# A change to a kernel

A Trainium2 kernel in Tile for eight cores. Each change is traced through the code before it is run; then its result is given, and at the end why.

## The inputs

From the reference program:

~~~python
D_MODEL = 1024
BATCH = 1
SEQ = 1024
DEPTH = 2
CTX_LEN = 256
GRID_W = 64
ROPE_BASE = 10000.0
Q_BLOCK = 128
EPS = 1e-6
D_MIX = D_MODEL
SSD_WIDTH = D_MIX // 2
SSD_HEAD_DIM = 64
SSD_HEADS = SSD_WIDTH // SSD_HEAD_DIM
SSD_GROUPS = 2
SSD_STATE = 128
SSD_CHUNK = 128
CONV_K = 5
XBC_DIM = SSD_WIDTH + 2 * SSD_GROUPS * SSD_STATE
GQA_WIDTH = D_MIX // 4
GQA_HEAD_DIM = 64
GQA_HEADS = GQA_WIDTH // GQA_HEAD_DIM
GQA_KV_HEADS = GQA_HEADS // 2
DIFF_WIDTH = D_MIX // 4
DIFF_V_DIM = 64
DIFF_HEADS = DIFF_WIDTH // DIFF_V_DIM
DIFF_QK_DIM = DIFF_V_DIM // 2
IN_SPLITS = (
    ("xbc", XBC_DIM), ("z", SSD_WIDTH), ("dt", 2 * SSD_HEADS),
    ("gq", GQA_HEADS * GQA_HEAD_DIM), ("gk", GQA_KV_HEADS * GQA_HEAD_DIM),
    ("gv", GQA_KV_HEADS * GQA_HEAD_DIM), ("gg", GQA_WIDTH),
    ("dq", 2 * DIFF_HEADS * DIFF_QK_DIM), ("dk", 2 * DIFF_HEADS * DIFF_QK_DIM),
    ("dv", DIFF_HEADS * DIFF_V_DIM), ("dg", DIFF_WIDTH),
)
IN_COLS = sum(s for _, s in IN_SPLITS)
~~~

The reference program's inputs, by name, type and shape, before any split over the cores:

~~~text
x: bfloat16 [1, 1024, 1024]
c: bfloat16 [1, 1024]
ctx: bfloat16 [1, 256, 1024]
c_ctx: bfloat16 [1024]
w_mod: bfloat16 [2, 1024, 3072]
b_mod: bfloat16 [2, 3072]
g_pre: bfloat16 [2, 1024]
g_post: bfloat16 [2, 1024]
w_in: bfloat16 [2, 1024, 3344]
conv_w: bfloat16 [2, 5, 1024]
conv_b: bfloat16 [2, 1024]
a_log_fwd: bfloat16 [2, 8]
a_log_bwd: bfloat16 [2, 8]
dt_bias_fwd: bfloat16 [2, 8]
dt_bias_bwd: bfloat16 [2, 8]
d_skip: bfloat16 [2, 8]
ssd_norm_g: bfloat16 [2, 512]
q_norm_g: bfloat16 [2, 64]
k_norm_g: bfloat16 [2, 64]
diff_lambda: bfloat16 [2, 4, 32]
diff_norm_g: bfloat16 [2, 64]
w_out: bfloat16 [2, 1024, 1024]
~~~

## The kernel

This version passes the check below. Parts that the changes do not touch are left out, as marked.

~~~python
# ... lines 1 to 3 stand in the diff
F32 = mybir.dt.float32
F16 = mybir.dt.float16
BF = mybir.dt.bfloat16
AF = mybir.ActivationFunctionType
OP = mybir.AluOpType
# ... lines 9 to 14 stand in the diff
        "x": (None, m, None),
        "ctx": (None, m, None),
        "w_mod": (None, None, m),
        "b_mod": (None, m),
    }
def _consts():
    i = np.arange(128)
    t, j = i % 32, i // 32
    le = (i[:, None] <= i[None, :]).astype(np.float32)
# ... lines 24 to 29 left out
    c16 = np.concatenate(
        [np.eye(128, dtype=np.float32), le, ge, gt, lt, np.ones((128, 128), np.float32), le * s, ge * s,
         le * blk, ge * blk, gt * blk, lt * blk, le * blk * s, ge * blk * s, bm4], 1).astype(np.float16)
    c32 = np.concatenate([np.eye(128, dtype=np.float32), (t[:, None] == t[None, :]).astype(np.float32), bm4], 1).astype(np.float32)
    n = np.arange(1024)
    rows, cols = n // 64, n % 64
    def ang(dim):
        q = dim // 4
        inv = (10000.0 ** (-np.arange(q, dtype=np.float32) / q)).astype(np.float32)
        return np.concatenate([rows[:, None] * inv, cols[:, None] * inv], 1).astype(np.float32)
    ag, ad = ang(64), ang(32)
# ... lines 41 to 106 stand in the diff
        stackA = cp.tile([122, 128], BF, name="stackA")
        early_loads()
        late_loads()
        def gate(t, dep):
            P.tensor_copy(t, dep)
        def load_w(l, gates, first=False):
            w = {}
            def ld(name, width, pieces, deps):
                t = cp.tile([128, 8 * width + min(width, 512)], BF, tag=name, name=name)
                tv = t[:, 0:8 * width].rearrange("p (k n) -> p k n", k=8)
                if name == "wzg":
                    w["wz"] = (t, tv, width)
                    w["wg"] = (t[:, 512:], tv[:, :, 512:], width)
# ... lines 120 to 137 stand in the diff
        def load_wo(l, dep):
# ... lines 139 to 145 stand in the diff
        id16 = cc(0)
        LE, GE, GT, LT, ONE, LES, GES = (cc(i) for i in range(1, 8))
        LEC, GEC, GTC, LTC, LECS, GECS = (cc(i) for i in range(8, 14))
        BM4 = cc(14, 4)
        id32, J4 = c32[:, 0:128], c32[:, 128:256]
        mhalf = cp.tile([128, 8], F32, name="mhalf")
        P.memset(mhalf[:], -0.5)
# ... lines 153 to 158 left out
        ps = psum()
# ... lines 160 to 171 left out
        def modulate(l):
            ps = psum()
            for t in range(3):
                for k in range(8):
                    T.matmul(ps[:, 4 * t:4 * t + 4], lhsT=wmt[:, l, k, 128 * t:128 * t + 128], rhs=s4[:, k, :], start=(k == 0), stop=(k == 7))
            m1 = sb([128, 3, 4], F32, "m1")
            V.tensor_copy(m1[:], ps[:, 0:12].rearrange("p (t f) -> p t f", f=4))
            ms = sb([128, 3, 2], F32, "modsend%d" % l)
            V.tensor_tensor(ms[:], m1[:, :, 0:2], m1[:, :, 2:4], OP.add)
            V.tensor_tensor(ms[:], ms[:], colB[:, 32 + 3 * l:35 + 3 * l].unsqueeze(2).to_broadcast([128, 3, 2]), OP.add)
# ... lines 182 to 191 stand in the diff
            A = cp.tile([128, 2, 8], F32, name="A%d" % l)
            B = cp.tile([128, 2, 8], F32, name="B%d" % l)
            mv = modall[l].rearrange("p m v -> p v m")
            gp = colB[:, 16 + 8 * l:24 + 8 * l].unsqueeze(1).to_broadcast([128, 2, 8])
            V.scalar_tensor_tensor(A[:], mv[:, :, 8:16], 1.0, gp, OP.add, OP.mult)
            V.tensor_copy(B[:], mv[:, :, 0:8])
            Am.append(A)
            Bm.append(B)
# ... lines 200 to 205 left out
        d0 = ms0[0:1, 0, 0:1]
# ... lines 207 to 212 left out
        gdram = [dp.tile([16, 128], F32, name="gdram%d" % l) for l in range(2)]
        Gc = cp.tile([128, 256], F32, name="Gc")
        Gl = []
        def load_G(l):
            mv = modall[l].rearrange("p m v -> p v m")
            gq = colA[:, 104 + 8 * l:112 + 8 * l].unsqueeze(1).to_broadcast([128, 2, 8])
            V.tensor_tensor(g32[:, l], mv[:, :, 16:24], gq, OP.mult)
            ps = psum()
# ... lines 221 to 234 stand in the diff
        vcs = cp.tile([128, 2, 65], F16, name="vcs")
        qaug = cp.tile([128, 5, 128], F16, name="qaug")
# ... lines 237 to 239 left out
        edges = cp.tile([128, 10, 64], F16, name="edges")
        vctx = cp.tile([128, 2, 6, 65], F16, name="vctx")
        V.memset(edges[:, 0:1, :], 0.0)
        V.memset(edges[:, 9:10, :], 0.0)
# ... lines 244 to 284 left out
        def build_diag(l):
            diag = cp.tile([128, 40, 128], BF, tag="diag", name="diag")
            cwb = cp.tile([128, 40], BF, tag="cwb", name="cwb")
            P.tensor_copy(cwb[:], colA[:, 40 * l:40 * l + 40])
            for a in range(0, 40, 20):
                P.affine_select(diag[:, a:a + 20, :], cwb[:, a:a + 20].unsqueeze(2).to_broadcast([128, 20, 128]), pattern=[[0, 20], [-1, 128]], compare_op=OP.is_equal, fill=0.0, base=0, channel_multiplier=1)
            return diag
        def norm1(l):
            junk = sb([128, 1024], F32, "big1")
            ss = sb([128, 2], F32, "ss")
            rs = sb([128, 2], F32, "rs")
# ... lines 296 to 312 left out
        def norm2(l, psu):
            u32 = sb([128, 8, 160], F32, "u32")
            uhi = sb([128, 8, 160], F16, "uhi")
            ulo = sb([128, 8, 160], F16, "ulo")
            for hf in range(2):
                for k in range(4):
                    kk = 4 * hf + k
# ... lines 320 to 328 left out
            for hf in range(2):
                for k in range(4):
                    kk = 4 * hf + k
# ... lines 332 to 336 left out
        for l in range(2):
            last = l == 1
# ... lines 339 to 341 left out
            u32, uhi, ulo = norm2(l, psu)
            def proj(ps, off, wn, c0, n, lo):
                tv = w[wn][1]
# ... lines 345 to 348 left out
            def projc(ps, off, wn, offs, n, lo):
                t, _, width = w[wn]
# ... lines 351 to 364 left out
            xbcT = sb([128, 8, 168], F16, "xbcT")
            for t0 in range(0, 8, 3):
                nt = min(3, 8 - t0)
                ps = pbig()
                for t in range(nt):
                    for k in range(8):
                        T.matmul(ps[:, 160 * t:160 * t + 160], lhsT=w["wx"][1][:, k, 128 * (t0 + t):128 * (t0 + t) + 128], rhs=uhi[:, k, :], start=(k == 0), stop=(k == 7))
                pv = ps[:, 0:160 * nt].rearrange("p (t n) -> p t n", n=160)
                S.activation(xbcT[:, t0:t0 + nt, 2:130], pv[:, :, 0:128], AF.Copy)
                V.tensor_copy(xbcT[:, t0:t0 + nt, 134:166], pv[:, :, 128:160])
                if t0 < 6:
                    P.tensor_tensor(ulo[:, 4 * (t0 // 3):4 * (t0 // 3) + 4], u32[:, 4 * (t0 // 3):4 * (t0 // 3) + 4], uhi[:, 4 * (t0 // 3):4 * (t0 // 3) + 4], OP.subtract)
# ... lines 377 to 386 stand in the diff
                diag = build_diag(0)
            psdt = psum()
            proj(psdt, 0, "wdt", 0, 16, False)
            t, _, width = w["wdt"]
# ... lines 391 to 414 left out
            def do_rope(E, src, n, d, tab, tg, out=None):
# ... lines 416 to 420 left out
                s0 = rope[:, tab + d:tab + d + hd].unsqueeze(1).to_broadcast([128, n, hd])
# ... lines 422 to 460 left out
            S.activation(ks2[:, :, 0:128], ps[:, 0:512].rearrange("p (s t) -> p s t", t=128), AF.Copy)
            V.tensor_copy(ks2[:, :, 128:160], ps[:, 512:640].rearrange("p (a b) -> p a b", b=32))
            ps = psum(F16)
            proj(psq, 256, "wqd", 0, 256, True)
            for i in range(3):
                T.transpose(ps[:, 128 * i:128 * i + 128], kaug[:, i, :], id16)
            S.activation(ks1[:, :, 0:128], ps[:, 0:256].rearrange("p (s t) -> p s t", t=128), AF.Copy)
            V.tensor_copy(ks1[:, :, 128:160], ps[:, 256:384].rearrange("p (a b) -> p a b", b=64)[:, :, 0:32])
            kr1 = cp.tile([128, 8, 2, 160], F16, tag="kr1", name="kr1")
# ... lines 470 to 481 stand in the diff
            V.tensor_tensor(dA[:, 0:16], dt[:, 0:16], nega[:, l], OP.mult)
            V.tensor_tensor(dA[:, 16:20], dt[:, 16:20], negac[:, l], OP.mult)
            dAx = sb([128, 4, 4], F16, "dAx")
            V.tensor_tensor(dAx[:], dA[:, 16:20].unsqueeze(1).to_broadcast([128, 4, 4]), BM4.unsqueeze(2).to_broadcast([128, 4, 4]), OP.mult)
            pse = psum()
            sp = [(0, GT, dA[:, 0:8]), (8, LT, dA[:, 8:16]), (16, LE, dA[:, 0:8]), (24, GE, dA[:, 8:16]), (32, ONE, dA[:, 0:16]),
                  (48, GTC, dA[:, 16:18]), (50, LTC, dA[:, 18:20]), (52, LEC, dA[:, 16:18]), (54, GEC, dA[:, 18:20]), (56, ONE, dAx[:].rearrange("p a b -> p (a b)"))]
            for o, m, r in sp:
                n = r.shape[1]
# ... lines 491 to 531 left out
            qn = normB(q3(psq[:, 0:256], 64), 4, r6q, rbc[:, 64 * l:64 * l + 64].unsqueeze(1).to_broadcast([128, 4, 64]), "q", V)
# ... lines 533 to 536 left out
            if not last:
                augq(P, qaug[:, 4:5], qnc[:, 0:1], 64)
                augq(P, daq[:, 8:10], qcv[:, 0:2], 32)
            daqv = daq[:].rearrange("p (t a) b -> p t (a b)", a=2)
# ... lines 541 to 557 stand in the diff
                S.activation(t_[:, 0:n], src, AF.Tanh, scale=0.5)
                V.scalar_tensor_tensor(out, t_[:, 0:n], 1.0, src, OP.add, OP.mult)
            def qtrans(dst, src, a, n):
                ps = psum(F16)
                for i in range(n):
                    T.transpose(ps[:, 128 * i:128 * i + 128], src(i), id16)
# ... lines 564 to 568 left out
            mx = sb([128, 12, 3], F32, "mx%d" % l)
            kcx = cp.tile([128, 6, 256], F16, tag="wv", name="kcx")
            def klat(ks):
                return kr1[:, :, ks, 0:128] if ks < 2 else kr2[:, :, ks - 2, 0:128]
# ... lines 573 to 577 left out
            def passA(*gr):
# ... lines 579 to 585 stand in the diff
                        else:
                            T.matmul(ps[:, 0:256], lhsT=qTA[rw, qs, :], rhs=kcx[rw, ks, :], start=True, stop=True)
                            V.tensor_reduce(mx[:, i, 2:3], ps[:, 0:256], AX.X, OP.max)
            osb = sb([128, 12, 65], F32, "osb")
# ... lines 590 to 596 stand in the diff
                    for i in gr:
# ... lines 598 to 622 left out
            snd = cp.tile([128, 8, 260], F32, tag="diag", name="snd1")
            uc = sb([128, 8, 164], F16, "uc")
            def conv(t0):
                nt = min(3, 8 - t0)
                ps = pbig()
                for t in range(nt):
                    row = 80 + 8 * l + t0 + t
# ... lines 630 to 633 left out
                tt = sb([128, 3, 164], F32, "convt")
                S.activation(tt[:, 0:nt], pv, AF.Tanh, scale=0.5)
                V.scalar_tensor_tensor(uc[:, t0:t0 + nt], tt[:, 0:nt], 1.0, pv, OP.add, OP.mult)
            ev = edges[:].rearrange("p r (t e) -> p r t e", e=8)
            left = ev[:, bass.ds(pid_v, 1)].rearrange("p a t e -> p (a t) e")
# ... lines 639 to 739 left out
            for d in range(2):
                xs = sb([128, 8, 64], F16, "xs%d" % d)
                V.tensor_tensor(xs[:], x3, dds[:, 8 * d:8 * d + 8].unsqueeze(2).to_broadcast([128, 8, 64]), OP.mult)
# ... lines 743 to 745 left out
                S.activation(snd[:, :, 64 * d:64 * d + 64], ps[:].rearrange("p (h d) -> p h d", d=64), AF.Copy)
            for d in range(2):
                ps = psum()
# ... lines 749 to 758 stand in the diff
            hist = cp.tile([128, 8, 256], F32, tag="wqd", name="hist")
            def hs(i, kd):
                return hist[:, i, 64 * kd:64 * kd + 64]
            def rc(i, kd):
                return rcv[:, i, 64 * kd:64 * kd + 64]
            def step(dst, src, i, kd):
                V.scalar_tensor_tensor(dst, src, rcv[:, i, 256 + kd:257 + kd], rc(i, kd), OP.mult, OP.add)
            def scan():
                step(hs(2, 2), rc(0, 2), 1, 2)
# ... lines 768 to 782 left out
            wo = load_wo(l, mx[0:1, 3, 0:1])
# ... lines 784 to 796 left out
            if not last:
                mxc = sb([128, 3], F32, "mxc")
# ... lines 799 to 805 stand in the diff
                    V.tensor_reduce(mxc[:, kd:kd + 1], ps[:, 0:256], AX.X, OP.max)
                V.tensor_scalar(qaug[:, 4, 64:65], mxc[:, 0:1], -1.0, None, OP.mult)
                V.tensor_scalar(daq[:, 8:10, 32], mxc[:, 1:3], -1.0, None, OP.mult)
            scan()
# ... lines 810 to 819 stand in the diff
                diag_next = build_diag(1)
            passV(4, 5)
            passS(8, 9)
            if l == 0:
                coef(1)
# ... lines 825 to 828 left out
            if not last:
# ... lines 830 to 836 stand in the diff
                    for t in range(2):
# ... lines 838 to 840 left out
                    S.activation(ptc[:, kd], ps[:, 0:256].rearrange("p (a b) -> p a b", a=2), AF.Exp, scale=(0.125 if kd == 0 else 32.0 ** -0.5))
# ... lines 842 to 855 left out
            ysb = sb([128, 512], F32, "ysb")
# ... lines 857 to 877 left out
                s4_ = sb([128, 4], F32, "ds" + tg)
# ... lines 879 to 885 left out
            def ssd_a(y, nh, off, eo, gate, cross, tg):
                for d in range(2):
                    t_ = sb([128, nh, 64], F32, "yo" + tg)
# ... lines 889 to 912 left out
            if not last:
# ... lines 914 to 918 left out
                for d in range(2):
                    for j in range(4):
                        T.matmul(ps[32 * j:32 * j + 32, 128 * d:128 * d + 128].rearrange("p (h d) -> p h d", d=64), lhsT=uc[:, 6 + j // 2, 132:164], rhs=r2[:, 2 * j:2 * j + 2, 128 + 64 * d:192 + 64 * d], start=True, stop=True, tile_position=(0, 32 * j))
                r1c = ssd_a(yscb[:], 2, [ps[:, 0:128], ps[:, 128:256]], 16, gcz[:, 0:128], True, "c")
# ... lines 923 to 929 stand in the diff
                        T.matmul(pso[n][:], lhsT=yT[:, c, 0:128], rhs=wo[:, c, 512 * n:512 * n + 512], start=(c == 0), stop=(c == 7))
            V.tensor_scalar(ytok[:, 0:4, :].rearrange("p a b -> p (a b)"), ysb[:], r1[:], None, OP.mult)
# ... lines 932 to 935 left out
            V.tensor_tensor(yT[:, 0:4, 0:128], pv[:, 0:4], sgc.unsqueeze(2).to_broadcast([128, 4, 128]), OP.mult)
# ... lines 937 to 945 left out
            jk = sb([128, 1024], F32, "big1")
# ... lines 947 to 952 left out
            td = sb([128, 1024], F32, "big2")
            if last:
                hallt = cp.tile([128, 8704], BF, tag="wx", name="hallt")
            for n in range(2):
                sl = slice(512 * n, 512 * n + 512)
                V.scalar_tensor_tensor(td[:, sl], pso[n][:], ro_[:], Gl[l][:, sl], OP.mult, OP.mult)
                if not last:
                    V.tensor_tensor(h[:, sl], h[:, sl], td[:, sl], OP.add)
                else:
# ... lines 962 to 972 stand in the diff
                V.tensor_scalar(ytc[:, 0, :], yscb[:], r1c[:], None, OP.mult)
                att_d2(ddc, r4c, 1, gcz[:, 192:256].unsqueeze(1), ytc[:, 1:2, 64:128])
                ps = psum(F16)
                T.transpose(ps[:, 0:128], ytc[:, 0, :], id16)
                V.tensor_tensor(yT[:, 0:4, 128:160], ps[:, 0:128].rearrange("p (a b) -> p a b", a=4), sgc.unsqueeze(2).to_broadcast([128, 4, 32]), OP.mult)
# ... lines 978 to 985 left out
                for c in range(8):
                    for j in range(4):
                        T.matmul(ps[32 * j:32 * j + 32, 0:256], lhsT=yT[:, c, 128:160], rhs=wo[:, c, 256 * j:256 * j + 256], start=(c == 0), stop=(c == 7), tile_position=(0, 32 * j))
                sc1 = sb([128, 1], F32, "sc1")
                S.activation(jk[:, 0:256], ps[:, 0:256], AF.Square, accum_out=sc1[:])
# ... lines 991 to 994 left out
                rstd(rc1[:], sc1[:], 1, 1.0 / 1024, EPS)
                tdc = sb([128, 256], F32, "tdc")
                V.scalar_tensor_tensor(tdc[:], ps[:, 0:256], rc1[:], Gc[:], OP.mult, OP.mult)
# ... lines 998 to 1002 stand in the diff
~~~

## The check

Each version is built for the chip and then run in the instruction-level simulator with its race detector on. The run must end, and the outputs must be finite and agree with the reference within bounds. A version can fail by a data race, a semaphore race, a deadlock, NaN or inf, wrong values, a read of memory that it has not written, or a refusal by the build. The simulator fills memory that was never written with NaN and refuses most reads of bytes that still belong to an earlier tile. Tile gives a tile its slot at its first write; tiles of one tag take their slots in the order in which the code first writes them, while other ready work may be reordered; a deadlock over slots is found when the kernel is built. The race detector takes semaphore waits and drains, with what follows from them, as order. Queue order serves between TensorE's matmuls and transposes, except in the row-tile case below; on another engine it does not order a compute instruction's write after an earlier compute instruction's read, whatever the distance. It also counts as data races, when nothing orders them, two engines on one PSUM bank and 32-partition quadrant, reads included; two matmuls from different row tiles of one tiling mode into one bank and quadrant; and two Pool instructions in which different Q7 cores both read or both write the same 16 partitions, the cores being counted from each operand's start partition. A wait on an engine's compute instruction covers its earlier compute instructions. Most reads of SBUF or PSUM bytes last written under another tensor's name are refused, padding included.

## Change 1, to the kernel above

~~~diff
--- before.py
+++ after.py
@@ -1,3 +1,6 @@
+import contextlib
+import heapq
+import itertools
 import numpy as np
 from concourse import mybir
 import concourse.bass as bass
@@ -9,6 +12,241 @@
 AX = mybir.AxisListType
 G8 = [list(range(8))]
 EPS = 1e-6
+SIZES = {'wx': 17408, 'wzg': 17408, 'kr2': 12288, 'diag': 10240, 'wqd': 9216, 'wv': 6912, 'vr': 6240, 'u32': 5120, 'kr1': 5120, 'r2': 4096, 'big1': 4096, 'big2': 4096, 'Gl': 4096, 'xbcT': 2688, 'rt1e': 2048, 'rt2e': 2048, 'u32b': 2048, 'ysb': 2048, 'th_a': 2048, 'th_b': 2048, 'convt': 1968, 'rt1k': 1024, 'sqq': 1024, 'qnq': 1024, 'xs0': 1024, 'xs1': 1024, 'dql': 1024, 'g32t': 512, 'cwb': 80}
+ESZ = {F32: 4, F16: 2, BF: 2}
+ISAP = bass.AP
+class Lazy:
+    def __init__(self, tile, proto, chain=()):
+        self.tile, self.proto, self.chain = tile, proto, chain
+    def _do(self, name, *a, **k):
+        return Lazy(self.tile, getattr(self.proto, name)(*a, **k), self.chain + ((name, a, k),))
+    def __getitem__(self, key):
+        return self._do("__getitem__", key)
+    def rearrange(self, *a, **k):
+        return self._do("rearrange", *a, **k)
+    def unsqueeze(self, *a):
+        return self._do("unsqueeze", *a)
+    def to_broadcast(self, *a):
+        return self._do("to_broadcast", *a)
+    @property
+    def shape(self):
+        return self.proto.shape
+    def resolve(self):
+        ap = self.tile.view()
+        for name, a, k in self.chain:
+            ap = getattr(ap, name)(*a, **k)
+        return ap
+class Dyn:
+    def __init__(self, cls, shape, dt):
+        self.cls, self.shape, self.dt, self.slot, self.left, self.uid = cls, shape, dt, None, 0, ("dyn", id(self))
+        self.idx = len(cls.keep)
+        cls.keep.append(self)
+    def view(self, slot=None):
+        ap = self.cls.phys[self.slot if slot is None else slot][:, :]
+        if self.dt != F32:
+            ap = ap.bitcast(self.dt)
+        return shaped(ap, self.shape)
+class DynClass:
+    def __init__(self, phys, window):
+        self.phys, self.free, self.keep, self.first, self.window = phys, list(range(len(phys))), [], 0, window
+    def admits(self, d):
+        while self.keep[self.first].slot is not None:
+            self.first += 1
+        return len(self.free) > 0 and (d.idx - self.first) <= self.window[min(len(self.free), len(self.window)) - 1]
+    def tile(self, shape, dt):
+        d = Dyn(self, shape, dt)
+        return Lazy(d, d.view(0))
+def shaped(ap, shape):
+    n = int(np.prod(shape[1:]))
+    ap = ap[0:shape[0], 0:n]
+    if len(shape) > 2:
+        nm = "abcde"[:len(shape) - 1]
+        ap = ap.rearrange("p (%s) -> p %s" % (" ".join(nm), " ".join(nm)), **{c: int(v) for c, v in zip(nm, shape[1:])})
+    return ap
+def is_ap(x):
+    return isinstance(x, (Lazy, ISAP))
+def box(x):
+    ap = x.proto if isinstance(x, Lazy) else x
+    key = x.tile.uid if isinstance(x, Lazy) else ap.name
+    sp = str(ap.space)
+    if "SB" not in sp and "PSUM" not in sp or ap.symbolic:
+        return key, 0, 1 << 30, 0, 1 << 40
+    row = ap.ap[0][0]
+    off = ap.offset % row if row else 0
+    p0 = ap.start_partition()
+    ext = sum((n - 1) * s for s, n in ap.ap[1:]) + 1
+    es = ESZ[ap.dtype]
+    return key, p0, p0 + ap.ap[0][1], off * es, (off + ext) * es
+def nfree(x):
+    ap = x.proto if isinstance(x, Lazy) else x
+    return int(np.prod([int(v) for v in ap.shape[1:]]))
+class Op:
+    __slots__ = ("eng", "fn", "reads", "writes", "dur", "lat", "nbytes", "deps", "succ", "prio", "nd", "start", "end", "avail", "seq", "dyns", "hold")
+class Proxy:
+    def __init__(self, rec, eng, real):
+        self.rec, self.eng, self.real = rec, eng, real
+    def __getattr__(self, name):
+        def call(*a, **k):
+            self.rec.call(self.eng, self.real, name, a, k)
+        return call
+def cost(eng, name, a, k):
+    aps = [x for x in list(a) + list(k.values()) if is_ap(x)]
+    n = max(nfree(x) for x in aps)
+    if eng == "PE":
+        out = a[0]
+        c = nfree(out)
+        f = 4 if any((x.proto if isinstance(x, Lazy) else x).dtype == F32 for x in aps[1:]) else 1
+        return max(c, 64) * f / 1900.0
+    if eng == "DVE":
+        fast = name in ("tensor_tensor", "tensor_copy", "tensor_scalar") and all((x.proto if isinstance(x, Lazy) else x).dtype != F32 and "PSUM" not in str((x.proto if isinstance(x, Lazy) else x).space) for x in aps)
+        return 0.07 + n / (1900.0 if fast else 960.0)
+    if eng == "ACT":
+        return 0.12 + n / 1400.0
+    d = 0.1 + n / (1050.0 if name in ("affine_select", "memset") else 570.0)
+    if OP.pow in a:
+        d += 0.35
+    return d
+class Rec:
+    def __init__(self):
+        self.ops = []
+        self.hist = {}
+        self.last = {}
+    def add(self, eng, fn, reads, writes, dur, lat, nbytes=0):
+        o = Op()
+        o.eng, o.fn, o.dur, o.lat, o.nbytes = eng, fn, dur, lat, nbytes
+        o.seq = len(self.ops)
+        o.deps, o.succ = set(), []
+        o.dyns = []
+        for x in list(reads) + list(writes):
+            if isinstance(x, Lazy) and x.tile not in o.dyns:
+                o.dyns.append(x.tile)
+        for x, wr in [(x, False) for x in reads] + [(x, True) for x in writes]:
+            key, p0, p1, b0, b1 = box(x)
+            hs = self.hist.setdefault(key, [])
+            keepl = []
+            for h in hs:
+                (q0, q1, c0, c1, hw, hop) = h
+                if hop is o:
+                    keepl.append(h)
+                    continue
+                if (wr or hw) and q0 < p1 and p0 < q1 and c0 < b1 and b0 < c1:
+                    o.deps.add(hop)
+                    if wr and p0 <= q0 and q1 <= p1 and b0 <= c0 and c1 <= b1 and not isinstance(x, Lazy):
+                        continue
+                elif isinstance(x, Lazy) and eng == "PE" and hop.eng == "PE" and wr and hw:
+                    o.deps.add(hop)
+                keepl.append(h)
+            keepl.append((p0, p1, b0, b1, wr, o))
+            self.hist[key] = keepl
+        if eng == "SP":
+            if eng in self.last:
+                o.deps.add(self.last[eng])
+            self.last[eng] = o
+        self.ops.append(o)
+        return o
+    def call(self, eng, real, name, a, k):
+        writes = [a[0] if a and is_ap(a[0]) else k["out"]]
+        if k.get("accum_out") is not None:
+            writes.append(k["accum_out"])
+        reads = [x for x in list(a[1:]) + [v for kk, v in k.items() if kk not in ("out", "accum_out")] if is_ap(x)]
+        def fn():
+            rs = lambda x: x.resolve() if isinstance(x, Lazy) else x
+            getattr(real, name)(*[rs(x) for x in a], **{kk: rs(v) for kk, v in k.items()})
+        if name == "dma_start":
+            out = k["out"]
+            ap = out.proto if isinstance(out, Lazy) else out
+            nb = int(np.prod([int(v) for v in ap.shape])) * ESZ[ap.dtype]
+            self.add(eng, fn, reads, writes, {"SP": 0.38, "ACT": 0.4, "POOL": 0.5}[eng], 0.0, nb)
+        else:
+            self.add(eng, fn, reads, writes, cost(eng, name, a, k), 0.2 if eng in ("PE", "ACT") else 0.08)
+    def schedule(self):
+        ops = self.ops
+        for o in ops:
+            for d in o.deps:
+                d.succ.append(o)
+        for o in reversed(ops):
+            tail = max([s.prio for s in o.succ], default=0.0)
+            extra = o.lat if not o.nbytes else 2.5 + o.nbytes / 350e3
+            o.prio = tail + o.dur + extra
+        left = {}
+        for o in ops:
+            o.nd = len(o.deps)
+            for d in o.dyns:
+                d.left += 1
+        engs = ["POOL", "PE", "DVE", "ACT", "SP"]
+        ready = {e: [] for e in engs}
+        pend = {e: [] for e in engs}
+        free = {e: 0.0 for e in engs}
+        dmaq = 0.0
+        ev = []
+        tie = itertools.count()
+        for o in ops:
+            if o.nd == 0:
+                heapq.heappush(ready[o.eng], (-o.prio, o.seq, o))
+        t = 0.0
+        order = []
+        times = [0.0]
+        done = 0
+        n = len(ops)
+        rel = []
+        while done < n:
+            while ev and ev[0][0] <= t + 1e-9:
+                _, _, kind, o = heapq.heappop(ev)
+                if kind == 0:
+                    heapq.heappush(ready[o.eng], (-o.prio, o.seq, o))
+                elif kind == 1:
+                    o.cls.free.append(o.slot)
+            progress = False
+            for e in engs:
+                if free[e] > t + 1e-9 or not ready[e]:
+                    continue
+                skipped = []
+                pick = None
+                while ready[e]:
+                    it = heapq.heappop(ready[e])
+                    o = it[2]
+                    need = [d for d in o.dyns if d.slot is None]
+                    if all(d.cls.admits(d) for d in need):
+                        pick = o
+                        break
+                    skipped.append(it)
+                for it in skipped:
+                    heapq.heappush(ready[e], it)
+                if pick is None:
+                    continue
+                o = pick
+                for d in o.dyns:
+                    if d.slot is None:
+                        d.slot = d.cls.free.pop(0)
+                o.start = t
+                o.end = t + o.dur
+                free[e] = o.end
+                if o.nbytes:
+                    st = max(o.end + 0.5, dmaq)
+                    dmaq = st + o.nbytes / 350e3
+                    o.avail = dmaq + 1.6
+                else:
+                    o.avail = o.end + o.lat
+                order.append(o)
+                done += 1
+                progress = True
+                for d in o.dyns:
+                    d.left -= 1
+                    if d.left == 0:
+                        heapq.heappush(ev, (o.avail, next(tie), 1, d))
+                for s in o.succ:
+                    s.nd -= 1
+                    if s.nd == 0:
+                        r = 0.0
+                        for d in s.deps:
+                            r = max(r, d.end if (d.eng == s.eng and not d.nbytes) else d.avail)
+                        heapq.heappush(ev, (r, next(tie), 0, s))
+                heapq.heappush(ev, (o.end, next(tie), 2, None))
+            if not progress:
+                if not ev:
+                    raise RuntimeError("schedule stuck with %d of %d" % (done, n))
+                t = max(t, ev[0][0])
+        return order
 def input_shard_spec():
     m = ("core_a", "core_b", "hbm")
     return {
@@ -41,66 +279,86 @@
     rope = np.concatenate([np.cos(ag), np.cos(ag), -np.sin(ag), np.sin(ag), np.cos(ad), np.cos(ad), -np.sin(ad), np.sin(ad)], 1).astype(np.float32)
     jsel = (np.arange(4)[:, None] == j[None, :]).astype(np.float32).astype(np.float16)
     return c16, c32, rope, jsel
-def kernel(tc, ins, outs, dbg=None):
+def kernel(tc, ins, outs):
     nc = tc.nc
-    V, S, P, T = nc.vector, nc.scalar, nc.gpsimd, nc.tensor
+    rec = Rec()
+    V, S, P, T, Q = (Proxy(rec, e, x) for e, x in (("DVE", nc.vector), ("ACT", nc.scalar), ("POOL", nc.gpsimd), ("PE", nc.tensor), ("SP", nc.sync)))
     c16n, c32n, ropen, jseln = _consts()
     c16d = nc.inline_tensor(c16n, name="c16tab")
     c32d = nc.inline_tensor(c32n, name="c32tab")
     roped = nc.inline_tensor(ropen, name="ropetab")
     jseld = nc.inline_tensor(jseln, name="jseltab")
     w_in, w_out = ins["w_in"], ins["w_out"]
-    import contextlib
     st = contextlib.ExitStack()
     with st:
-        cp = st.enter_context(tc.sbuf_pool(name="cp", bufs=1))
-        wk = cp
-        pt = st.enter_context(tc.sbuf_pool(name="pt", bufs=4))
-        pp = st.enter_context(tc.psum_pool(name="pp", bufs=2))
-        pa = st.enter_context(tc.psum_pool(name="pa", bufs=2))
-        pb = st.enter_context(tc.psum_pool(name="pb", bufs=4))
+        cpool = st.enter_context(tc.sbuf_pool(name="cp", bufs=1))
+        ppool = st.enter_context(tc.psum_pool(name="pp", bufs=1))
+        class Static:
+            def __init__(self):
+                self.phys = {}
+            def tile(self, shape, dt, tag=None, name=None):
+                key = tag or name
+                nb = int(np.prod(shape[1:])) * ESZ[dt]
+                if key not in self.phys:
+                    w = (max(SIZES.get(key, 0), nb) + 3) // 4
+                    self.phys[key] = cpool.tile([128, w], F32, name="t_" + key)
+                ap = self.phys[key][:, :]
+                if dt != F32:
+                    ap = ap.bitcast(dt)
+                return shaped(ap, shape)
+        cp = Static()
+        pclass = DynClass([ppool.tile([128, 512], F32, name="bank%d" % i) for i in range(8)], (0, 1, 4, 12, 30))
+        ptclass = DynClass([cpool.tile([128, 640], F32, name="ptb%d" % i) for i in range(4)], (0,))
         dp = st.enter_context(tc.tile_pool(name="dp", bufs=1, space=bass.MemoryType.DRAM))
         def psum(dt=F32):
-            return pp.tile([128, 512] if dt == F32 else [128, 1024], dt, tag="p", name="ps")
+            return pclass.tile([128, 512] if dt == F32 else [128, 1024], dt)
         def pbig():
-            return pb.tile([128, 512], F32, tag="b", name="psb")
+            return pclass.tile([128, 512], F32)
         share = {"osb": "big1", "qTA": "rt1e", "qTB": "rt2e", "yT": "xbcT", "ondl": "u32", "Lm8_1": "ysb", "rt1q": "rt1e",
                  "rt2q": "rt2e", "rt1d": "convt", "rt2d": "rt1k", "yjk": "th_a", "yol": "th_b", "ytok": "u32b", "rr8_0": "u32", "rr8_1": "u32b", "ongl": "convt", "hb0": "xs0", "hb1": "xs1", "xsc0": "sqq", "xsc1": "qnq", "tdc": "dql"}
         def sb(shape, dt, tag):
-            return wk.tile(shape, dt, tag=share.get(tag, tag), name=tag)
+            return cp.tile(shape, dt, tag=share.get(tag, tag), name=tag)
+        def xch(*parts):
+            def fn():
+                with tc.collective(replica_groups=G8, shared_outs=[p[0] for p in parts], sems=len(parts)) as c_:
+                    incs = [c_.remote_dma_broadcast_einops(p[1][0], p[1][1], remote_sem=sem, **p[2]) for p, sem in zip(parts, c_.sems)]
+                    for p, sem, inc in zip(parts, c_.sems, incs):
+                        c_.wait_inc(sem, inc, acquire=[p[0]])
+            nb = sum(int(np.prod([int(v) for v in p[0].shape])) * ESZ[p[0].dtype] for p in parts)
+            rec.add("POOL", fn, [p[1][1] for p in parts], [p[0] for p in parts], 0.15 * len(parts), 1.9 + nb / 360e3)
         pid_sp = nc.sync.partition_id()
         pid_v = nc.vector.partition_id()
         stackB = cp.tile([38, 128], BF, name="stackB")
-        nc.sync.dma_start(out=stackB[0:8, :], in_=ins["c"][0, :].rearrange("(a b) -> a b", b=128))
-        nc.sync.dma_start(out=stackB[8:16, :], in_=ins["c_ctx"][:].rearrange("(a b) -> a b", b=128))
+        Q.dma_start(out=stackB[0:8, :], in_=ins["c"][0, :].rearrange("(a b) -> a b", b=128))
+        Q.dma_start(out=stackB[8:16, :], in_=ins["c_ctx"][:].rearrange("(a b) -> a b", b=128))
         c16 = cp.tile([128, c16n.shape[1]], F16, name="c16")
-        nc.scalar.dma_start(out=c16[:, 0:128], in_=c16d[:, 0:128])
-        nc.scalar.dma_start(out=stackB[16:32, :], in_=ins["g_pre"][:, :].rearrange("l (a b) -> (l a) b", b=128))
-        nc.scalar.dma_start(out=stackB[32:38, :], in_=ins["b_mod"][:, :].rearrange("l (a b) -> (l a) b", b=128))
+        S.dma_start(out=c16[:, 0:128], in_=c16d[:, 0:128])
+        S.dma_start(out=stackB[16:32, :], in_=ins["g_pre"][:, :].rearrange("l (a b) -> (l a) b", b=128))
+        S.dma_start(out=stackB[32:38, :], in_=ins["b_mod"][:, :].rearrange("l (a b) -> (l a) b", b=128))
         wmt = cp.tile([128, 2, 8, 384], BF, tag="kr2", name="wmt")
-        nc.sync.dma_start(out=wmt[:, 0], in_=ins["w_mod"][0].rearrange("(k p) n -> p k n", p=128))
+        Q.dma_start(out=wmt[:, 0], in_=ins["w_mod"][0].rearrange("(k p) n -> p k n", p=128))
         xb = cp.tile([128, 1024], BF, tag="r2", name="xb")
-        nc.sync.dma_start(out=xb[:], in_=ins["x"][0])
+        Q.dma_start(out=xb[:], in_=ins["x"][0])
         cb = cp.tile([128, 256], BF, name="cb")
         for j in range(4):
-            nc.sync.dma_start(out=cb[32 * j:32 * j + 32, :], in_=ins["ctx"][0, :, 256 * j:256 * j + 256])
+            Q.dma_start(out=cb[32 * j:32 * j + 32, :], in_=ins["ctx"][0, :, 256 * j:256 * j + 256])
         c32 = cp.tile([128, 260], F32, name="c32")
-        nc.sync.dma_start(out=c32[:], in_=c32d[:, :])
+        Q.dma_start(out=c32[:], in_=c32d[:, :])
         def late_loads():
             ro = 0
             for nm, n in (("q_norm_g", 128), ("k_norm_g", 128), ("diff_lambda", 256), ("dt_bias_fwd", 16), ("dt_bias_bwd", 16), ("a_log_fwd", 16), ("a_log_bwd", 16), ("d_skip", 16)):
                 src = ins[nm]
                 src = src[:, :, :].rearrange("a b c -> (a b c)") if len(src.shape) == 3 else src[:, :].rearrange("a b -> (a b)")
-                nc.gpsimd.dma_start(out=rowc[0:1, ro:ro + n], in_=src.unsqueeze(0))
+                P.dma_start(out=rowc[0:1, ro:ro + n], in_=src.unsqueeze(0))
                 rof[nm] = ro
                 ro += n
         def early_loads():
-            nc.scalar.dma_start(out=stackA[0:80, :], in_=ins["conv_w"][:, :, :].rearrange("l k (t b) -> (l k t) b", b=128))
-            nc.scalar.dma_start(out=stackA[80:96, :], in_=ins["conv_b"][:, :].rearrange("l (t b) -> (l t) b", b=128))
-            nc.scalar.dma_start(out=stackA[96:104, :], in_=ins["ssd_norm_g"][:, :].rearrange("l (t b) -> (l t) b", b=128))
-            nc.scalar.dma_start(out=stackA[104:120, :], in_=ins["g_post"][:, :].rearrange("l (t b) -> (l t) b", b=128))
+            S.dma_start(out=stackA[0:80, :], in_=ins["conv_w"][:, :, :].rearrange("l k (t b) -> (l k t) b", b=128))
+            S.dma_start(out=stackA[80:96, :], in_=ins["conv_b"][:, :].rearrange("l (t b) -> (l t) b", b=128))
+            S.dma_start(out=stackA[96:104, :], in_=ins["ssd_norm_g"][:, :].rearrange("l (t b) -> (l t) b", b=128))
+            S.dma_start(out=stackA[104:120, :], in_=ins["g_post"][:, :].rearrange("l (t b) -> (l t) b", b=128))
             for b in range(2):
-                nc.scalar.dma_start(out=stackA[120:122, 64 * b:64 * b + 64], in_=ins["diff_norm_g"][:, :])
+                S.dma_start(out=stackA[120:122, 64 * b:64 * b + 64], in_=ins["diff_norm_g"][:, :])
         rope = cp.tile([128, 192], F32, name="rope")
         rowc = cp.tile([1, 592], BF, name="rowc")
         rof = {}
@@ -120,18 +378,18 @@
                 for (d0, s0, n), dep in zip(pieces, deps):
                     if dep is not None:
                         gate(tv[0:1, 0, d0:d0 + 1], dep)
-                    nc.sync.dma_start(out=tv[:, :, d0:d0 + n], in_=w_in[l, :, s0:s0 + n].rearrange("(k p) n -> p k n", p=128))
+                    Q.dma_start(out=tv[:, :, d0:d0 + n], in_=w_in[l, :, s0:s0 + n].rearrange("(k p) n -> p k n", p=128))
                 w[name] = (t, tv, width)
             ld("wdt", 16, [(0, 1536, 16)], [None])
             ld("wx", 1024, [(0, 0, 512), (512, 512, 512)], gates[0:2])
             if first:
-                nc.sync.dma_start(out=rope[:], in_=roped[bass.ds(pid_sp * 128, 128), :])
-                nc.sync.dma_start(out=c16[:, 128:], in_=c16d[:, 128:])
+                Q.dma_start(out=rope[:], in_=roped[bass.ds(pid_sp * 128, 128), :])
+                Q.dma_start(out=c16[:, 128:], in_=c16d[:, 128:])
             ld("wqg", 384, [(0, 1552, 384)], gates[2:3])
             ld("wqd", 512, [(0, 2320, 512)], gates[3:4])
             if first:
                 gate(wmt[0:1, 1, 0, 0:1], gates[3])
-                nc.sync.dma_start(out=wmt[:, 1], in_=ins["w_mod"][1].rearrange("(k p) n -> p k n", p=128))
+                Q.dma_start(out=wmt[:, 1], in_=ins["w_mod"][1].rearrange("(k p) n -> p k n", p=128))
             ld("wv", 384, [(0, 1936, 128), (128, 2832, 256)], [gates[4], None])
             ld("wzg", 1024, [(0, 1024, 512), (512, 2064, 256), (768, 3088, 256)], [gates[5], gates[6], None])
             return w
@@ -139,7 +397,7 @@
             wo = cp.tile([128, 8, 1024], BF, tag="wzg", name="wo")
             for a in range(2):
                 gate(wo[0:1, 4 * a, 0:1], dep)
-                nc.sync.dma_start(out=wo[:, 4 * a:4 * a + 4, :], in_=w_out[l, 512 * a:512 * a + 512, :].rearrange("(k p) n -> p k n", p=128))
+                Q.dma_start(out=wo[:, 4 * a:4 * a + 4, :], in_=w_out[l, 512 * a:512 * a + 512, :].rearrange("(k p) n -> p k n", p=128))
             return wo
         def cc(i, n=128):
             return c16[:, 128 * i:128 * i + n]
@@ -182,10 +440,7 @@
             return ms
         def modexch(l, ms):
             ma = cp.tile([128, 8, 6], F32, name="modall%d" % l)
-            with tc.collective(replica_groups=G8, shared_outs=[ma[:]], sems=1) as c_:
-                (rv,) = c_.sems
-                inc = c_.remote_dma_broadcast_einops(ma[:], ms[:].rearrange("p t v -> p (t v)"), remote_sem=rv, repeat="R p f -> S p R f")
-                c_.wait_inc(rv, inc, acquire=[ma[:]])
+            xch((ma[:], (ma[:], ms[:].rearrange("p t v -> p (t v)")), dict(repeat="R p f -> S p R f")))
             modall.append(ma[:].rearrange("p r (t v) -> p (r t) v", v=2))
         Am, Bm = [], []
         def coef(l):
@@ -221,14 +476,14 @@
             T.transpose(ps[0:16, 0:128], g32[:, l].rearrange("p v j -> p (v j)"), id32)
             g32t = cp.tile([16, 128], F32, tag="g32t", name="g32t")
             V.tensor_copy(g32t[:], ps[0:16, 0:128])
-            nc.sync.dma_start(out=gdram[l][:], in_=g32t[:])
+            Q.dma_start(out=gdram[l][:], in_=g32t[:])
             gflat = gdram[l][:].rearrange("(v j) p -> v (j p)", v=2)
             g = cp.tile([128, 1024], F32, tag="Gl", name="Gl%d" % l)
             Gl.append(g)
-            nc.sync.dma_start(out=g[:], in_=gflat[0].partition_broadcast(128))
+            Q.dma_start(out=g[:], in_=gflat[0].partition_broadcast(128))
             if l == 0:
                 for j in range(4):
-                    nc.sync.dma_start(out=Gc[32 * j:32 * j + 32, :], in_=gflat[1, 256 * j:256 * j + 256].partition_broadcast(32))
+                    Q.dma_start(out=Gc[32 * j:32 * j + 32, :], in_=gflat[1, 256 * j:256 * j + 256].partition_broadcast(32))
         ks1 = cp.tile([128, 2, 160], F16, name="ks1")
         ks2 = cp.tile([128, 4, 160], F16, name="ks2")
         vsv = cp.tile([128, 6, 65], F16, name="vsv")
@@ -377,10 +632,7 @@
             es = sb([128, 8, 8], F16, "es")
             for i, a in enumerate((2, 128, 134, 164)):
                 P.tensor_copy(es[:, :, 2 * i:2 * i + 2], xbcT[:, :, a:a + 2])
-            with tc.collective(replica_groups=G8, shared_outs=[edges[:]], sems=1) as c_:
-                (rv,) = c_.sems
-                inc = c_.remote_dma_broadcast_einops(edges[:, 1:9, :], es[:].rearrange("p t e -> p (t e)"), remote_sem=rv, repeat="R p f -> S p R f")
-                c_.wait_inc(rv, inc, acquire=[edges[:]])
+            xch((edges[:], (edges[:, 1:9, :], es[:].rearrange("p t e -> p (t e)")), dict(repeat="R p f -> S p R f")))
             if l == 0:
                 const_prep()
                 const_prep2()
@@ -470,12 +722,7 @@
             if l == 0:
                 ms1 = modulate(1)
             kr2 = cp.tile([128, 8, 4, 160], F16, tag="kr2", name="kr2")
-            with tc.collective(replica_groups=G8, shared_outs=[kr1[:], kr2[:]], sems=2) as c_:
-                ra, rb = c_.sems
-                i1 = c_.remote_dma_broadcast_einops(kr1[:].rearrange("p r s t -> p r (s t)"), ks1[:].rearrange("p s t -> p (s t)"), remote_sem=ra, repeat="R p f -> S p R f")
-                i2 = c_.remote_dma_broadcast_einops(kr2[:].rearrange("p r s t -> p r (s t)"), ks2[:].rearrange("p s t -> p (s t)"), remote_sem=rb, repeat="R p f -> S p R f")
-                c_.wait_inc(ra, i1, acquire=[kr1[:]])
-                c_.wait_inc(rb, i2, acquire=[kr2[:]])
+            xch((kr1[:], (kr1[:].rearrange("p r s t -> p r (s t)"), ks1[:].rearrange("p s t -> p (s t)")), dict(repeat="R p f -> S p R f")), (kr2[:], (kr2[:].rearrange("p r s t -> p r (s t)"), ks2[:].rearrange("p s t -> p (s t)")), dict(repeat="R p f -> S p R f")))
             dt = sb([128, 20], F32, "dt")
             V.scalar_tensor_tensor(dt[:], dtv[:], 0.0, dta[:], OP.max, OP.add)
             dA = sb([128, 20], F16, "dA")
@@ -541,17 +788,13 @@
             V.tensor_copy(vcs[:, :, 0:64], q3(psv[:, 384:512], 64))
             vr = cp.tile([128, 8, 390], F16, tag="vr", name="vr")
             vcd = dp.tile([8, 128, 130], F16, tag="vcd%d" % l, name="vcd%d" % l)
-            with tc.collective(replica_groups=G8, shared_outs=[vr[:], vcd[:]], sems=2) as c_:
-                ra, rb = c_.sems
-                i1 = c_.remote_dma_broadcast_einops(vcd[:], vcs[:].rearrange("p a b -> p (a b)"), remote_sem=ra, repeat="R p f -> S R p f")
-                i2 = c_.remote_dma_broadcast_einops(vr[:], vsv[:].rearrange("p a b -> p (a b)"), remote_sem=rb, repeat="R p f -> S p R f")
-                c_.wait_inc(ra, i1, acquire=[vcd[:]])
-                c_.wait_inc(rb, i2, acquire=[vr[:]])
+            xch((vcd[:], (vcd[:], vcs[:].rearrange("p a b -> p (a b)")), dict(repeat="R p f -> S R p f")))
+            xch((vr[:], (vr[:], vsv[:].rearrange("p a b -> p (a b)")), dict(repeat="R p f -> S p R f")))
             for t in range(2):
                 for b in range(4):
                     src = vcd[4 * t + b].rearrange("(j q) (v d) -> q j v d", j=4, v=2)
-                    nc.sync.dma_start(out=vctx[32 * b:32 * b + 32, t, 0:2, :], in_=src[:, 0::2, 0, :])
-                    nc.sync.dma_start(out=vctx[32 * b:32 * b + 32, t, 2:6, :], in_=src[:, :, 1, :])
+                    Q.dma_start(out=vctx[32 * b:32 * b + 32, t, 0:2, :], in_=src[:, 0::2, 0, :])
+                    Q.dma_start(out=vctx[32 * b:32 * b + 32, t, 2:6, :], in_=src[:, :, 1, :])
             L8 = [intra_L(8, rr8, (GT, LT), d) for d in range(2)]
             def silu2(out, src, n, tag):
                 t_ = sb([128, 512], F32, "th_" + tag)
@@ -579,7 +822,7 @@
                 for ch in range(3):
                     for i in gr:
                         qs, ks, rw = head(i)
-                        ps = pa.tile([128, 512], F32, tag="a", name="psa")
+                        ps = pclass.tile([128, 512], F32)
                         if ch < 2:
                             T.matmul(ps[:], lhsT=qTA[rw, qs, :], rhs=klat(ks)[rw, 4 * ch:4 * ch + 4], start=True, stop=True)
                             V.tensor_reduce(mx[:, i, ch:ch + 1], ps[:], AX.X, OP.max)
@@ -590,7 +833,7 @@
             pts = {}
             def passS(*gr):
                 for i in gr:
-                    pts[i] = pt.tile([128, 10, 128], F16, tag="pt", name="pt")
+                    pts[i] = ptclass.tile([128, 10, 128], F16)
                 for ch in range(3):
                     tiles = {}
                     nkt = 4 if ch < 2 else 2
@@ -749,10 +992,7 @@
                 T.matmul(ps[:], lhsT=bt[:, 2, :], rhs=xscs[d][:].rearrange("p j h d -> p (j h d)"), start=True, stop=True)
                 S.activation(snd[:, :, 128 + 64 * d:192 + 64 * d], ps[:].rearrange("p (h d) -> p h d", d=64), AF.Copy)
             rcv = cp.tile([128, 8, 260], F32, tag="wx", name="rcv1")
-            with tc.collective(replica_groups=G8, shared_outs=[rcv[:]], sems=1) as c_:
-                (rv,) = c_.sems
-                inc = c_.remote_dma_broadcast_einops(rcv[:], snd[:], remote_sem=rv, rearrange="R p S f -> S p R f")
-                c_.wait_inc(rv, inc, acquire=[rcv[:]])
+            xch((rcv[:], (rcv[:], snd[:]), dict(rearrange="R p S f -> S p R f")))
             passS(1)
             passA(6, 7)
             passV(0)
@@ -799,7 +1039,7 @@
                 krow = [(0, slice(0, 128)), (1, slice(0, 64)), (1, slice(64, 128))]
                 for kd in range(3):
                     a, rw = krow[kd]
-                    ps = pa.tile([128, 512], F32, tag="a", name="psa")
+                    ps = pclass.tile([128, 512], F32)
                     for j in range(4):
                         ks = j // 2 if kd == 0 else 2 + j
                         T.matmul(ps[32 * j:32 * j + 32, 0:256], lhsT=qcA[rw, a, 32 * j:32 * j + 32], rhs=kcx[rw, ks, :], start=True, stop=True, tile_position=(rw.start, 32 * j))
@@ -810,10 +1050,7 @@
             s2 = cp.tile([128, 8, nk], BF, tag="big2", name="s2_%d" % l)
             S.activation(s2[:], hist[:, :, 0:nk], AF.Copy)
             r2 = cp.tile([128, 8, nk], BF, tag="r2", name="r2_%d" % l)
-            with tc.collective(replica_groups=G8, shared_outs=[r2[:]], sems=1) as c_:
-                (rv,) = c_.sems
-                inc = c_.remote_dma_broadcast_einops(r2[:], s2[:], remote_sem=rv, rearrange="R p S f -> S p R f")
-                c_.wait_inc(rv, inc, acquire=[r2[:]])
+            xch((r2[:], (r2[:], s2[:]), dict(rearrange="R p S f -> S p R f")))
             if not last:
                 m_ = [mx[0:1, i, 0:1] for i in range(12)]
                 wnext = load_w(1, [m_[4], m_[4], m_[6], m_[6], None, None, None])
@@ -830,7 +1067,7 @@
                 qtrans(qcB, qs_c, 0, 2)
                 Gms2 = intra_G(2, 1, [B4], [C4], (LECS, GECS))
                 L2 = [intra_L(2, rr2, (GTC, LTC), d) for d in range(2)]
-                ptc = pt.tile([128, 3, 2, 128], F16, tag="pt", name="ptc")
+                ptc = ptclass.tile([128, 3, 2, 128], F16)
                 for kd in range(3):
                     a, rw = krow[kd]
                     ps = pbig()
@@ -923,7 +1160,7 @@
             dsc = colA[:, 120 + l:121 + l]
             sgc = colA[:, 96 + 4 * l:100 + 4 * l]
             yT = sb([128, 8, 160], F16, "yT")
-            pso = [pa.tile([128, 512], F32, tag="a", name="pso") for _ in range(2)]
+            pso = [pclass.tile([128, 512], F32) for _ in range(2)]
             def oproj(cs):
                 for c in cs:
                     for n in range(2):
@@ -962,11 +1199,8 @@
                     hb = sb([128, 512], BF, "hb%d" % n)
                     V.tensor_tensor(hb[:], h[:, sl], td[:, sl], OP.add)
                     hall = hallt[:, 4096 * n:4096 * n + 4096].rearrange("p (r c) -> p r c", r=8)
-                    with tc.collective(replica_groups=G8, shared_outs=[hall], sems=1) as c_:
-                        (rv,) = c_.sems
-                        inc = c_.remote_dma_broadcast_einops(hall, hb[:], remote_sem=rv, repeat="R p f -> S p R f")
-                        c_.wait_inc(rv, inc, acquire=[hall])
-                    nc.sync.dma_start(out=outs[0][0, :, sl].rearrange("(r p) c -> p r c", p=128), in_=hall)
+                    xch((hall, (hall, hb[:]), dict(repeat="R p f -> S p R f")))
+                    Q.dma_start(out=outs[0][0, :, sl].rearrange("(r p) c -> p r c", p=128), in_=hall)
             if not last:
                 att_g(oc[:, 0:1], 1, gcz[:, 128:192].unsqueeze(1), ytc[:, 1:2, 0:64], "c")
                 ddc, r4c = att_d1(oc[:, 1:3], 1, "c")
@@ -998,5 +1232,6 @@
                 V.tensor_tensor(hc[:], hc[:], tdc[:], OP.add)
                 w = wnext
                 diag = diag_next
-            if dbg is not None:
-                dbg(tc, l, locals())
+        with tc.manual_schedule(engines={mybir.EngineType.Pool, mybir.EngineType.PE, mybir.EngineType.DVE, mybir.EngineType.Activation}):
+            for o in rec.schedule():
+                o.fn()
~~~

### Trace

1. The hunks in order.
- Imports and the scheduler: `SIZES`, `Lazy`, `Dyn`, `DynClass`, `box`, `Rec` and `schedule`.
- Kernel head: `V, S, P, T, Q` become recording proxies. `Static` gives one F32 tile per tag. Eight tiles `bank0..7` replace the pools of 2+2+4 PSUM buffers. Four tiles `ptb` replace pool `pt`. `xch` wraps the collectives.
- DMA hunks: each `nc.sync.dma_start` becomes `Q.dma_start`, and the scalar and gpsimd ones go through `S` and `P`.
- Collective hunks: modall, edges, kr1/kr2, rcv, r2 and hall become `xch`. The vcd/vr pair becomes two collectives.
- `psa`, `pso`, `pts` and `ptc` become `Dyn` tiles.
- End: `dbg` goes, and the recorded instructions are emitted under `tc.manual_schedule` for four engines.

2. Do the fixed sizes cover each user of a tag? `wx`: 8·1024+512 = 8704 BF elements = 17408 bytes; `hallt` is 17408 and `rcv` 8·260·4 = 8320. `wzg`: 17408, with `wo` 16384. `kr2`: `wmt` 2·8·384·2 = 12288, and `kr2` itself 10240. `diag`: 10240, with `snd` 8320. `wqd`: (4096+512)·2 = 9216, with `hist` 8192. `wv`: 6912, with `kcx` 3072. `big1`: 4096, with `osb` 3120. `big2`: `td` 4096, `s2` at nk 256 also 4096. `xbcT`: 2688, with `yT` 2560. `dql`: 1024 = `tdc`. `xs0`: 1024 = `hb0`. `ptb` is 640·4 = 2560 = 10·128·2, and `ptc` needs 1536. Every printed user fits. The sharing and the sizes match the old tag maxima, so SBUF does not grow.

3. Are the names and lifetimes sound? A tag is now one tensor, so bytes left by a previous user carry the same name `t_wx`, and the refusal of another tile's bytes cannot arise there. Order between users then rests on byte overlap. `box` returns partition and byte ranges, and an entry is added when `(wr or hw)` and the ranges meet. For `rcv` over `wx`: the projections read `wx` and the collective writes 0..8320, so it depends on those reads. The next `load_w` gate and DMA write over `rcv`, after the scan's reads. That order holds.

4. Can the pruning lose an edge? An older entry is dropped only when the new write's box contains it, and only after `o.deps.add(hop)`. Anything later that overlaps the dropped box also overlaps the new one, hence depends on it and through it on the older one. Strided boxes are bounding ranges, which adds edges and drops none. Symbolic APs take `0, 1 << 30, 0, 1 << 40`, so `left = ev[:, bass.ds(pid_v, 1)]` conflicts with every write of `edges`.

5. Is the emitted order topological? `order.append(o)` happens at time t. A successor enters `ready` only after `s.nd == 0`, through an event at the latest end or avail. Hence each producer is emitted before its consumer, on all engines. Tile then derives its waits from that emitted order, so the waits point backwards and form no cycle. SP is not listed in `engines`, but its recorded instructions are chained by `self.last[eng]`, and Tile orders that queue from its own dependencies.

6. PSUM banks: can a new tile enter a bank too early? `d.left` reaches 0 only when every instruction that names the tile has been emitted. Only then does event kind 1 append the slot. The next tile's first write is therefore emitted later, on the same tensor `bankN`, and Tile sees it as a write after the earlier accesses. Old pools gave the same protection through releases.

7. Accumulation groups: `T.matmul(... start=(k == 0) ...)` clears bits over a whole bank and its quadrants, as the Trainium skill's PSUM page states. Could a group in other columns interleave? For writes to disjoint boxes of one `Dyn`, the `elif isinstance(x, Lazy) and eng == "PE" and hop.eng == "PE" and wr and hw` line adds an edge. So `psq` columns 0:256 finish before 256:512 start, as traced in program order. `pso[n]` holds a bank of its own across c = 0..7, and no other tile has that slot until its last reader. No partial sum is overwritten.

8. Two engines on one bank: an ACT read of one part and a DVE read of another get no `Rec` edge. Tile's same-bank tracking within a tensor closes that, because all views are of one `bankN` tensor. Row tiles: consecutive `passA` tiles use `rw` halves in separate `Dyn` tiles. If one reuses a bank, a DVE `tensor_reduce` lies between and carries the wait.

9. Can the scheduler get stuck? For PSUM the windows are 0, 1, 4, 12, 30 for 1, 2, 3, 4 and 5 or more free banks. With one free, only the oldest unplaced tile may take it. The `idx` is set at the tile call, so `pso` (indices a, a+1) may precede an F16 transpose tile a+2 that must be filled first. That has distance 2, which needs three free banks. By then earlier tiles drain, leaving most of the eight free. `ptclass` has window 0, and its first writes follow program order with at most four live, as the old pool required. The tiles in left-out lines cannot be counted, so a stuck schedule is not fully excluded. It would raise `RuntimeError` in the build.

10. The collectives. `xch` records its sources as reads and its `shared_outs` as writes, and is emitted on Pool. Every core has the same program and a deterministic order: the heaps break ties by `seq` and a counter, and the `succ` lists are filled in instruction order. So all cores meet the collectives in one order. Each part keeps its own semaphore and `wait_inc`. Splitting vcd and vr leaves one semaphore each, and both waits remain. The `Q` loads of `vctx` read DRAM `vcd` under its own name, which the collective writes, so they come after it.

11. Deferred views: `Lazy.resolve` replays the chain on `self.tile.view()`, whose slot is never reset. `rearrange`, `unsqueeze`, `to_broadcast`, indexing and `shape` cover every printed use on PSUM and `pt` tiles. `Static.tile` returns an AP, and printed uses slice, rearrange, unsqueeze or broadcast it. F16 and BF views are bitcasts with unchanged byte extents, so operands start on their element size. `accum_out` is added to the writes, and scalar-pointer operands in `a` count as reads.

12. Late capture: `fn` holds `a` and `k` from its own call, and in `xch` it holds `parts`, so loop variables do not leak. The loop that emits is inside `with st`, before the pools close. Any instruction on a tile that left-out lines issue through `nc.` directly would be emitted too early; none is printed.

13. Weighing. No certain fault was found. The riskiest new access is a PSUM tile placed in a reused `bankN`; it is closed by `if d.left == 0:` together with Tile's tracking on the one bank tensor. What remains is a build stop: a stuck schedule or a builder check on the new views. The forecast is a pass.

Verdict before the run: it passes the check (chance of passing: 70 in 100).

### Result

The version produced NaN or inf.

~~~text
concourse.bass_interp.WorkerFailure: Worker process crashed during simulation: 1 (exit code 1), 2 (exit code 1), 3 (exit code 1), 4 (exit code 1), 5 (exit code 1), 6 (exit code 1), 7 (exit code 1), 8 (exit code 1)
Worker 1 raised bass_rust.NonfiniteError: dt.float32@bank5_105_set:[[512, 128], [1, 256]]_acted has 11625 nonfinite elements, 35.4766845703125%
(The other workers' errors are in this exception's `raised`, and on stderr.)
~~~

## Trying a fix

The message reports 11625 of 128·256 elements nonfinite in an activation of `bank5`. No left-out activation can be excluded, but the Exp of context-key scores has that shape: `ps[:, 0:256]`, from `kcx`. `kcx` has tag `wv` and `wo` has tag `wzg`. `wnext = load_w(1, ...)` is recorded before `passS(8, 9)`, the `ptc` scores and the output projections that still read them. Formerly each new tile waited for every use of the old one, later-traced ones included. `Static` makes both one tensor, and `Rec.add` orders only by recording order, so layer 1's weights land first and BF bits are read as F16 keys. Step 2 checked sizes only. The load must be recorded after the layer's last reads; the priorities may still issue it earlier. `Gl1` over `Gl0` is likely the same slip, if `load_G(1)` is called during layer 0.

~~~diff
--- before.py
+++ after.py
@@ -469,4 +469,5 @@
         Gc = cp.tile([128, 256], F32, name="Gc")
         Gl = []
+        held, tail = [], []
         def load_G(l):
             mv = modall[l].rearrange("p m v -> p v m")
@@ -481,5 +482,10 @@
             g = cp.tile([128, 1024], F32, tag="Gl", name="Gl%d" % l)
             Gl.append(g)
-            Q.dma_start(out=g[:], in_=gflat[0].partition_broadcast(128))
+            def fill():
+                Q.dma_start(out=g[:], in_=gflat[0].partition_broadcast(128))
+            if l == 0 or tail:
+                fill()
+            else:
+                held.append(fill)
             if l == 0:
                 for j in range(4):
@@ -1054,5 +1060,4 @@
             if not last:
                 m_ = [mx[0:1, i, 0:1] for i in range(12)]
-                wnext = load_w(1, [m_[4], m_[4], m_[6], m_[6], None, None, None])
                 diag_next = build_diag(1)
             passV(4, 5)
@@ -1231,5 +1236,8 @@
                 V.scalar_tensor_tensor(tdc[:], ps[:, 0:256], rc1[:], Gc[:], OP.mult, OP.mult)
                 V.tensor_tensor(hc[:], hc[:], tdc[:], OP.add)
-                w = wnext
+                w = load_w(1, [m_[4], m_[4], m_[6], m_[6], None, None, None])
+                tail.append(True)
+                for fill in held:
+                    fill()
                 diag = diag_next
         with tc.manual_schedule(engines={mybir.EngineType.Pool, mybir.EngineType.PE, mybir.EngineType.DVE, mybir.EngineType.Activation}):
~~~

With the load recorded last, the writes to `t_wv` and `t_wzg` depend on every layer 0 read of `kcx` and `wo`, and layer 1's projections still depend on the loads. A held `Gl` fill would follow the layer 0 reads and costs no SBUF. All edges still point backwards. The risks are left-out code with the same early write on a shared tag, such as uses of `wz` after `load_wo`, and a changed schedule that gets stuck over PSUM banks. A pass is more likely than not. Chance of passing: 70 in 100.

The patched version passed the check.

The run confirms that recording the load later cures the failure, in the simulator and not on a chip. Which overwrite gave the nonfinite values is inferred: the lines that would read `kcx` after the old call are left out, and the printed `AF.Square` of `ps[:, 0:256]` has the same shape as the Exp. "The load must be recorded after the layer's last reads" is too strong: only a piece whose tag an earlier user still reads needs that. The printed lines show it for `wzg`, and for `wv` it rests on left-out reads of `kcx`. Tracking each tag's users in `Static` would also serve. The `Gl` hunks guess at where `load_G(1)` is called, and no run tested them alone. The loads now follow in the SP chain any left-out layer 0 DMA recorded after the old call.

## Why change 1 failed

The rule comes from the code: `Static.tile` returns the same bytes for every user of a tag, and `Rec.add` draws overlap edges in the order of recording. Before change 1 each `cp.tile` call was a new tile, whose first write waited for every access to the old one. On a chip the harm is real: `oproj` would multiply by layer 1's input weights (not run).

The trace in hindsight. Step 3 went wrong. It said that order "rests on byte overlap", checked one pair, `rcv` over `wx`, and concluded "That order holds". That pair does hold, since `scan()` is recorded before the load. It assumed that the other tags behave alike.

Step 2 had already listed the decisive pairs, `wo` in "wzg" and `kcx` in "wv", but only for size. The printed calls show the inversion: `wo = load_wo(...)`, then `load_w(1, ...)` with `ld("wzg", ...)`, then `rhs=wo[:, c, ...]` in `oproj`. An overlap edge there makes the matmul follow the overwrite.

Step 5 is right that producers come first, but a legal order of the recorded edges does not show that the right value is read. Step 13's "No certain fault was found" is false: the `wo` overwrite is certain from printed lines. Its "What remains is a build stop" is false for the same reason: wrong values remained, and the riskiest new access was a fixed tag buffer, not a reused bank. The stuck schedule feared in step 9 appeared neither in the failing run nor in the patched version.

To carry over. When per-call tiles of one tag become one fixed buffer ordered by record order, list for each tag every writer and reader in program order. Look for a prefetch recorded before the previous user's last read.
